# Attention block: reordered score, transpose and value steps, with the last head pair's steps moved inside the output projection

A Trainium2 kernel in Tile, reviewed for correctness before it was run.

## The reference

~~~python
import jax, jax.numpy as jnp
from jax import lax
import numpy as np
D_MODEL = 1024
BATCH = 1
SEQ = 256
DEPTH = 2
CHUNK = 64
N_MIXERS = 2
N_SB_LAYERS = (DEPTH + 1) // 2
N_RG_LAYERS = DEPTH // 2
SB_HEADS = 16
SB_HEAD_DIM = D_MODEL // SB_HEADS
Q_BLOCK = 128
RG_WIDTH = D_MODEL
RG_BLOCKS = 16
RG_BLOCK_DIM = RG_WIDTH // RG_BLOCKS
RG_CONV = 4
RG_C = 8.0
D_FF = 4 * D_MODEL
EPS = 1e-6
def rms_norm(x, g):
    xf = x.astype(jnp.float32)
    y = xf * lax.rsqrt(jnp.mean(xf * xf, axis=-1, keepdims=True) + EPS)
    return (y * g.astype(jnp.float32)).astype(x.dtype)
def stick_breaking_attention(h, w_qkv, w_o):
    B, S, _ = h.shape
    qkv = (h @ w_qkv).reshape(B, S, 3, SB_HEADS, SB_HEAD_DIM)
    q = qkv[:, :, 0].transpose(0, 2, 1, 3)
    k = qkv[:, :, 1].transpose(0, 2, 1, 3)
    v = qkv[:, :, 2].transpose(0, 2, 1, 3)
    scale = SB_HEAD_DIM ** -0.5
    outs = []
    for start in range(0, S, Q_BLOCK):
        end = start + Q_BLOCK
        qb = q[:, :, start:end]
        kb = k[:, :, :end]
        vb = v[:, :, :end]
        z = jnp.einsum('bhqd,bhkd->bhqk', qb, kb).astype(jnp.float32) * scale
        q_pos = start + jnp.arange(Q_BLOCK)[:, None]
        k_pos = jnp.arange(end)[None, :]
        mask = k_pos < q_pos
        log_keep = jnp.where(mask, jax.nn.log_sigmoid(-z), 0.0)
        after = lax.cumsum(log_keep, axis=3, reverse=True) - log_keep
        w = jnp.where(mask, jnp.exp(jax.nn.log_sigmoid(z) + after), 0.0)
        outs.append(jnp.einsum('bhqk,bhkd->bhqd', w.astype(vb.dtype), vb))
    o = jnp.concatenate(outs, axis=2).transpose(0, 2, 1, 3).reshape(B, S, D_MODEL)
    return o @ w_o
def causal_depthwise_conv(x, w, b):
    S = x.shape[1]
    xp = jnp.pad(x, ((0, 0), (RG_CONV - 1, 0), (0, 0)))
    y = b
    for tap in range(RG_CONV):
        y = y + xp[:, tap:tap + S] * w[tap]
    return y
def lru_combine(e1, e2):
    a1, b1 = e1
    a2, b2 = e2
    return a1 * a2, a2 * b1 + b2
def rglru_block(h, w_in, conv_w, conv_b, w_a, b_a, w_x, b_x, lam, w_o):
    B, S, _ = h.shape
    proj = h @ w_in
    gate = jax.nn.gelu(proj[..., :RG_WIDTH])
    xc = causal_depthwise_conv(proj[..., RG_WIDTH:], conv_w, conv_b)
    xh = xc.reshape(B, S, RG_BLOCKS, RG_BLOCK_DIM)
    r = jax.nn.sigmoid(jnp.einsum('bshi,hij->bshj', xh, w_a).reshape(B, S, RG_WIDTH) + b_a)
    i = jax.nn.sigmoid(jnp.einsum('bshi,hij->bshj', xh, w_x).reshape(B, S, RG_WIDTH) + b_x)
    log_a = (-RG_C * r.astype(jnp.float32)) * jax.nn.softplus(-lam.astype(jnp.float32))
    a = jnp.exp(log_a)
    mult = jnp.sqrt(-jnp.expm1(2.0 * log_a))
    bterm = mult * (i * xc).astype(jnp.float32)
    _, hs = lax.associative_scan(lru_combine, (a, bterm), axis=1)
    y = hs.astype(h.dtype) * gate
    return y @ w_o
def squared_relu_mlp(h, w1, w2):
    u = jax.nn.relu(h @ w1)
    return (u * u) @ w2
def first_inputs(seed: int = 0) -> dict:
    key = jax.random.key(seed)
    ks = jax.random.split(key, 20)
    f32 = jnp.float32
    res_scale = (2.0 * DEPTH) ** -0.5
    x = jax.random.normal(ks[0], (BATCH, SEQ, D_MODEL), f32)
    norm_mix = 1.0 + 0.02 * jax.random.normal(ks[1], (DEPTH, D_MODEL), f32)
    norm_mlp = 1.0 + 0.02 * jax.random.normal(ks[2], (DEPTH, D_MODEL), f32)
    mlp_w1 = jax.random.normal(ks[3], (DEPTH, D_MODEL, D_FF), f32) * D_MODEL ** -0.5
    mlp_w2 = jax.random.normal(ks[4], (DEPTH, D_FF, D_MODEL), f32) * (D_FF ** -0.5 * res_scale)
    sb_w_qkv = jax.random.normal(ks[5], (N_SB_LAYERS, D_MODEL, 3 * D_MODEL), f32) * D_MODEL ** -0.5
    sb_w_o = jax.random.normal(ks[6], (N_SB_LAYERS, D_MODEL, D_MODEL), f32) * (D_MODEL ** -0.5 * res_scale)
    rg_w_in = jax.random.normal(ks[7], (N_RG_LAYERS, D_MODEL, 2 * RG_WIDTH), f32) * D_MODEL ** -0.5
    rg_conv_w = jax.random.normal(ks[8], (N_RG_LAYERS, RG_CONV, RG_WIDTH), f32) * RG_CONV ** -0.5
    rg_conv_b = 0.01 * jax.random.normal(ks[9], (N_RG_LAYERS, RG_WIDTH), f32)
    rg_w_a = jax.random.normal(ks[10], (N_RG_LAYERS, RG_BLOCKS, RG_BLOCK_DIM, RG_BLOCK_DIM), f32) * RG_BLOCK_DIM ** -0.5
    rg_b_a = 0.01 * jax.random.normal(ks[11], (N_RG_LAYERS, RG_WIDTH), f32)
    rg_w_x = jax.random.normal(ks[12], (N_RG_LAYERS, RG_BLOCKS, RG_BLOCK_DIM, RG_BLOCK_DIM), f32) * RG_BLOCK_DIM ** -0.5
    rg_b_x = 0.01 * jax.random.normal(ks[13], (N_RG_LAYERS, RG_WIDTH), f32)
    u = jax.random.uniform(ks[14], (N_RG_LAYERS, RG_WIDTH), f32, 0.9, 0.999)
    s = u ** (1.0 / RG_C)
    rg_lambda = jnp.log(s) - jnp.log1p(-s)
    rg_w_o = jax.random.normal(ks[15], (N_RG_LAYERS, RG_WIDTH, D_MODEL), f32) * (RG_WIDTH ** -0.5 * res_scale)
    norm_final = 1.0 + 0.02 * jax.random.normal(ks[16], (D_MODEL,), f32)
    return {'x': x, 'norm_mix': norm_mix, 'norm_mlp': norm_mlp, 'mlp_w1': mlp_w1, 'mlp_w2': mlp_w2,
            'sb_w_qkv': sb_w_qkv, 'sb_w_o': sb_w_o, 'rg_w_in': rg_w_in, 'rg_conv_w': rg_conv_w,
            'rg_conv_b': rg_conv_b, 'rg_w_a': rg_w_a, 'rg_b_a': rg_b_a, 'rg_w_x': rg_w_x,
            'rg_b_x': rg_b_x, 'rg_lambda': rg_lambda, 'rg_w_o': rg_w_o, 'norm_final': norm_final}
def first_block(x, norm_mix, norm_mlp, mlp_w1, mlp_w2, sb_w_qkv, sb_w_o, rg_w_in, rg_conv_w,
              rg_conv_b, rg_w_a, rg_b_a, rg_w_x, rg_b_x, rg_lambda, rg_w_o, norm_final):
    ia = 0
    ib = 0
    for layer in range(DEPTH):
        h = rms_norm(x, norm_mix[layer])
        if layer % N_MIXERS == 0:
            y = stick_breaking_attention(h, sb_w_qkv[ia], sb_w_o[ia])
            ia += 1
        else:
            y = rglru_block(h, rg_w_in[ib], rg_conv_w[ib], rg_conv_b[ib], rg_w_a[ib], rg_b_a[ib],
                            rg_w_x[ib], rg_b_x[ib], rg_lambda[ib], rg_w_o[ib])
            ib += 1
        x = x + y
        h = rms_norm(x, norm_mlp[layer])
        x = x + squared_relu_mlp(h, mlp_w1[layer], mlp_w2[layer])
    return rms_norm(x, norm_final)
DEPTH_2 = 1
N_META = 16
CONV_CH = 512
CONV_KERNEL = 31
RWKV_WIDTH = 512
RWKV_HEAD = 64
RWKV_HEADS = RWKV_WIDTH // RWKV_HEAD
RANK_W = 64
RANK_A = 64
RANK_G = 128
N_BRANCH = 2
SHIFT_TOTAL = 3 * RWKV_WIDTH + RANK_W + RANK_A + RANK_G
IN_SPLITS = [CONV_CH, 2 * CONV_CH, 2 * CONV_CH + SHIFT_TOTAL]
IN_TOTAL = 2 * CONV_CH + SHIFT_TOTAL + N_BRANCH * D_MODEL
RWKV_SPLITS = [RWKV_WIDTH, 2 * RWKV_WIDTH, 3 * RWKV_WIDTH, 3 * RWKV_WIDTH + RANK_W, 3 * RWKV_WIDTH + RANK_W + RANK_A]
PEER_HEADS = 8
PEER_NKEYS = 128
PEER_EXPERTS = PEER_NKEYS * PEER_NKEYS
PEER_DHALF = 128
PEER_TOPK = 16
TOK_BLOCK = 256
RMS_EPS = 1e-6
LN_EPS = 1e-5
GN_EPS = 64e-5
def rmsnorm(x, g):
    xf = x.astype(jnp.float32)
    y = xf * lax.rsqrt(jnp.mean(xf * xf, axis=-1, keepdims=True) + RMS_EPS)
    return (y * g.astype(jnp.float32)).astype(x.dtype)
def token_shift(z):
    return jnp.pad(z[:, :-1], ((0, 0), (1, 0), (0, 0)))
def conformer_conv(val, gate, conv_w, conv_b, ln_g, ln_b, w_out):
    u = val * jax.nn.sigmoid(gate)
    y = lax.conv_general_dilated(
        u, conv_w[:, None, :].astype(u.dtype), window_strides=(1,),
        padding=[(CONV_KERNEL - 1, 0)], dimension_numbers=('NWC', 'WIO', 'NWC'),
        feature_group_count=CONV_CH) + conv_b
    yf = y.astype(jnp.float32)
    mean = jnp.mean(yf, axis=-1, keepdims=True)
    var = jnp.mean(jnp.square(yf - mean), axis=-1, keepdims=True)
    yn = (yf - mean) * lax.rsqrt(var + LN_EPS) * ln_g + ln_b
    return jax.nn.silu(yn).astype(val.dtype) @ w_out
def wkv7_scan(r, decay, k, v, kk, a):
    def step(S, inp):
        r_t, w_t, k_t, v_t, kk_t, a_t = inp
        sa = jnp.einsum('bhvk,bhk->bhv', S, kk_t)
        S = (S * w_t[:, :, None, :]
             - sa[..., None] * (kk_t * a_t)[:, :, None, :]
             + v_t[..., None] * k_t[:, :, None, :])
        return S, jnp.einsum('bhvk,bhk->bhv', S, r_t)
    B, T, H, N = r.shape
    S0 = jnp.zeros((B, H, N, N), jnp.float32)
    xs = tuple(jnp.moveaxis(z, 1, 0) for z in (r, decay, k, v, kk, a))
    _, o = lax.scan(step, S0, xs)
    return jnp.moveaxis(o, 0, 1)
def rwkv7_mix(z, mu, w0, w_up, a0, a_up, g_up, k_k, k_a, r_k, gn_g, gn_b, w_out):
    B, T, _ = z.shape
    zf = z.astype(jnp.float32)
    zf = zf + (token_shift(zf) - zf) * mu
    r, k, v, lw, la, lg = jnp.split(zf, RWKV_SPLITS, axis=-1)
    w = -jax.nn.softplus(-(w0 + jnp.tanh(lw) @ w_up)) - 0.5
    decay = jnp.exp(-jnp.exp(w))
    a = jax.nn.sigmoid(a0 + la @ a_up)
    g = jax.nn.sigmoid(lg) @ g_up
    hd = lambda t: t.reshape(B, T, RWKV_HEADS, RWKV_HEAD)
    kk = hd(k * k_k)
    kk = kk * lax.rsqrt(jnp.maximum(jnp.sum(kk * kk, axis=-1, keepdims=True), 1e-24))
    k = k * (1.0 + (a - 1.0) * k_a)
    r_h, k_h, v_h, a_h = hd(r), hd(k), hd(v), hd(a)
    o = wkv7_scan(r_h, hd(decay), k_h, v_h, kk, a_h)
    mean = jnp.mean(o, axis=-1, keepdims=True)
    var = jnp.mean(jnp.square(o - mean), axis=-1, keepdims=True)
    o = ((o - mean) * lax.rsqrt(var + GN_EPS)).reshape(B, T, RWKV_WIDTH) * gn_g + gn_b
    bonus = jnp.sum(r_h * k_h * r_k, axis=-1, keepdims=True) * v_h
    o = (o + bonus.reshape(B, T, RWKV_WIDTH)) * g
    return o.astype(z.dtype) @ w_out
def peer_ffn(x, w_q, sub_keys, expert_u, expert_v):
    B, T, D = x.shape
    n_tok = B * T
    n_blocks = -(-n_tok // TOK_BLOCK)
    pad = n_blocks * TOK_BLOCK - n_tok
    xt = jnp.pad(x.reshape(n_tok, D), ((0, pad), (0, 0))).reshape(n_blocks, TOK_BLOCK, D)
    K = PEER_TOPK
    def block(xb):
        q = (xb @ w_q).reshape(TOK_BLOCK, PEER_HEADS, 2, PEER_DHALF)
        s = jnp.einsum('thcd,hcnd->thcn', q, sub_keys).astype(jnp.float32)
        top_s, top_i = lax.top_k(s, K)
        cand = top_s[:, :, 0, :, None] + top_s[:, :, 1, None, :]
        best_s, best_c = lax.top_k(cand.reshape(TOK_BLOCK, PEER_HEADS, K * K), K)
        i1 = jnp.take_along_axis(top_i[:, :, 0], best_c // K, axis=-1)
        i2 = jnp.take_along_axis(top_i[:, :, 1], best_c % K, axis=-1)
        e = (i1 * PEER_NKEYS + i2).reshape(TOK_BLOCK, PEER_HEADS * K)
        gate = jax.nn.softmax(best_s, axis=-1).reshape(TOK_BLOCK, PEER_HEADS * K)
        u = expert_u[e]
        act = jax.nn.gelu(jnp.einsum('td,ted->te', xb, u), approximate=False)
        coef = (gate * act.astype(jnp.float32)).astype(xb.dtype)
        return jnp.einsum('te,ted->td', coef, expert_v[e])
    y = lax.map(block, xt)
    return y.reshape(n_blocks * TOK_BLOCK, D)[:n_tok].reshape(B, T, D)
def second_inputs(seed: int = 0) -> dict:
    key = jax.random.key(seed)
    ks = jax.random.split(key, 32)
    f32 = jnp.float32
    L = DEPTH_2
    D = D_MODEL
    def nrm(k, shape, s):
        return jax.random.normal(k, shape, f32) * s
    return {
        "x": nrm(ks[0], (BATCH, SEQ, D), 1.0),
        "meta_tokens": nrm(ks[1], (N_META, D), 1.0),
        "g_mix": 1.0 + nrm(ks[2], (L, D), 0.01),
        "w_in": nrm(ks[3], (L, D, IN_TOTAL), D ** -0.5),
        "conv_w": nrm(ks[4], (L, CONV_KERNEL, CONV_CH), CONV_KERNEL ** -0.5),
        "conv_b": nrm(ks[5], (L, CONV_CH), 0.01),
        "conv_ln_g": 1.0 + nrm(ks[6], (L, CONV_CH), 0.01),
        "conv_ln_b": nrm(ks[7], (L, CONV_CH), 0.01),
        "w_conv_out": nrm(ks[8], (L, CONV_CH, D), CONV_CH ** -0.5),
        "mu_shift": jax.random.uniform(ks[9], (L, SHIFT_TOTAL), f32),
        "w0": jax.random.uniform(ks[10], (L, RWKV_WIDTH), f32, -6.0, -1.0),
        "w_up": nrm(ks[11], (L, RANK_W, RWKV_WIDTH), 0.1 * RANK_W ** -0.5),
        "a0": nrm(ks[12], (L, RWKV_WIDTH), 0.1),
        "a_up": nrm(ks[13], (L, RANK_A, RWKV_WIDTH), 0.1 * RANK_A ** -0.5),
        "g_up": nrm(ks[14], (L, RANK_G, RWKV_WIDTH), RANK_G ** -0.5),
        "k_k": 0.85 + nrm(ks[15], (L, RWKV_WIDTH), 0.02),
        "k_a": 1.0 + nrm(ks[16], (L, RWKV_WIDTH), 0.02),
        "r_k": nrm(ks[17], (L, RWKV_HEADS, RWKV_HEAD), 0.1),
        "gn_g": 1.0 + nrm(ks[18], (L, RWKV_WIDTH), 0.01),
        "gn_b": nrm(ks[19], (L, RWKV_WIDTH), 0.01),
        "w_rwkv_out": nrm(ks[20], (L, RWKV_WIDTH, D), RWKV_WIDTH ** -0.5),
        "w_o": nrm(ks[21], (L, D, D), D ** -0.5),
        "g_ffn": 1.0 + nrm(ks[22], (L, D), 0.01),
        "w_q": nrm(ks[23], (L, D, PEER_HEADS * 2 * PEER_DHALF), D ** -0.5),
        "sub_keys": nrm(ks[24], (L, PEER_HEADS, 2, PEER_NKEYS, PEER_DHALF), PEER_DHALF ** -0.5),
        "expert_u": nrm(ks[25], (L, PEER_EXPERTS, D), D ** -0.5),
        "expert_v": nrm(ks[26], (L, PEER_EXPERTS, D), PEER_HEADS ** -0.5),
        "g_final": 1.0 + nrm(ks[27], (D,), 0.01),
    }
def second_block(x, meta_tokens, g_mix, w_in, conv_w, conv_b, conv_ln_g, conv_ln_b, w_conv_out,
              mu_shift, w0, w_up, a0, a_up, g_up, k_k, k_a, r_k, gn_g, gn_b, w_rwkv_out,
              w_o, g_ffn, w_q, sub_keys, expert_u, expert_v, g_final):
    B = x.shape[0]
    meta = jnp.broadcast_to(meta_tokens[None].astype(x.dtype), (B, N_META, D_MODEL))
    h = jnp.concatenate([meta, x], axis=1)
    for l in range(DEPTH_2):
        z = rmsnorm(h, g_mix[l]) @ w_in[l]
        conv_val, conv_gate, rwkv_in, gate_logits = jnp.split(z, IN_SPLITS, axis=-1)
        y_a = conformer_conv(conv_val, conv_gate, conv_w[l], conv_b[l], conv_ln_g[l], conv_ln_b[l], w_conv_out[l])
        y_b = rwkv7_mix(rwkv_in, mu_shift[l], w0[l], w_up[l], a0[l], a_up[l], g_up[l],
                        k_k[l], k_a[l], r_k[l], gn_g[l], gn_b[l], w_rwkv_out[l])
        gate_a, gate_b = jnp.split(jax.nn.sigmoid(gate_logits), N_BRANCH, axis=-1)
        h = h + (gate_a * y_a + gate_b * y_b) @ w_o[l]
        h = h + peer_ffn(rmsnorm(h, g_ffn[l]), w_q[l], sub_keys[l], expert_u[l], expert_v[l])
    return rmsnorm(h, g_final)[:, N_META:]
def setup_inputs(seed=0):
    out = dict(first_inputs(seed))
    for name, value in second_inputs(seed + 1).items():
        if name != "x":
            out[name + "_2"] = value
    return out
def reference(
    x, norm_mix, norm_mlp, mlp_w1, mlp_w2, sb_w_qkv, sb_w_o, rg_w_in, rg_conv_w, rg_conv_b,
    rg_w_a, rg_b_a, rg_w_x, rg_b_x, rg_lambda, rg_w_o, norm_final, meta_tokens_2, g_mix_2,
    w_in_2, conv_w_2, conv_b_2, conv_ln_g_2, conv_ln_b_2, w_conv_out_2, mu_shift_2, w0_2,
    w_up_2, a0_2, a_up_2, g_up_2, k_k_2, k_a_2, r_k_2, gn_g_2, gn_b_2, w_rwkv_out_2, w_o_2,
    g_ffn_2, w_q_2, sub_keys_2, expert_u_2, expert_v_2, g_final_2,
):
    x = first_block(
        x, norm_mix, norm_mlp, mlp_w1, mlp_w2, sb_w_qkv, sb_w_o, rg_w_in, rg_conv_w, rg_conv_b,
        rg_w_a, rg_b_a, rg_w_x, rg_b_x, rg_lambda, rg_w_o, norm_final,
    )
    return second_block(
        x, meta_tokens_2, g_mix_2, w_in_2, conv_w_2, conv_b_2, conv_ln_g_2, conv_ln_b_2,
        w_conv_out_2, mu_shift_2, w0_2, w_up_2, a0_2, a_up_2, g_up_2, k_k_2, k_a_2, r_k_2,
        gn_g_2, gn_b_2, w_rwkv_out_2, w_o_2, g_ffn_2, w_q_2, sub_keys_2, expert_u_2, expert_v_2,
        g_final_2,
    )
_drawn_inputs = setup_inputs
def setup_inputs(seed=0):
    import zlib
    import numpy as np
    out = dict(_drawn_inputs(seed))
    spreads = {}
    factors = {'rg_conv_b': 2.675,
     'rg_b_a': 53.542,
     'rg_b_x': 25.585,
     'g_mix_2': 3.629,
     'conv_b_2': 28.884,
     'conv_ln_g_2': 40.568,
     'conv_ln_b_2': 43.136,
     'w_up_2': 6.665,
     'k_k_2': 18.789,
     'k_a_2': 3.194,
     'gn_g_2': 49.368,
     'gn_b_2': 47.184,
     'g_ffn_2': 25.792,
     'g_final_2': 31.603}
    for name, (base, spread) in spreads.items():
        noise = np.random.default_rng([zlib.crc32(name.encode()), seed]).standard_normal(out[name].shape)
        drawn = base * np.exp(spread * noise) if base else spread * noise
        out[name] = __import__('jax').numpy.asarray(drawn.astype(out[name].dtype))
    for name, factor in factors.items():
        out[name] = (out[name] * factor).astype(out[name].dtype)
    return out
~~~

## The kernel before

This version passed the check below.

Parts that the change does not touch are left out, as marked.

~~~python
import math
from contextlib import ExitStack, nullcontext, nullcontext
import numpy as np
import concourse.bass as bass
import concourse.tile as tile
from concourse import mybir
from concourse._compat import with_exitstack
from concourse.masks import make_identity
F32 = mybir.dt.float32
F32R = mybir.dt.float32r
BF16 = mybir.dt.bfloat16
U32 = mybir.dt.uint32
AF = mybir.ActivationFunctionType
ALU = mybir.AluOpType
AX = mybir.AxisListType
PSUM = bass.MemoryType.PSUM
D = 1024
T = 256
DC = 8
EPS = 1e-6
LN_EPS = 1e-5
GN_EPS = 64e-5
W2_ORDER = ([20, 21] + list(range(12, 16)) + [j for i in range(4) for j in (4 + i, i)]
            + [8, 16, 9, 17, 10, 18, 11, 19] + list(range(22, 38)))
RG_ORDER = list(range(8, 16)) + list(range(8))
RG_MORE = 3
N_MORE = 4
EARLY = 8
N_RAW = 2
PE_MORE = 3
PE_RAW = 1
U_TOP = 60
STEPS = (3, 3, 2, 3)
U_LAG = 3
NEG = -1.0e30
CN_AT = 13
GN_AT = 11
HALVES = {("w_in2", j) for j in W2_ORDER[22:]}
_COLS = {}
def _col_table():
    off = 0
    for name, n in (
        ("norm_mix0", 8), ("norm_mix1", 8), ("norm_mlp0", 8), ("norm_mlp1", 8),
        ("rg_conv_w", 32), ("rg_conv_b", 8), ("rg_b_a", 8), ("rg_b_x", 8), ("rg_lambda", 8),
        ("g_mix", 8), ("conv_w", 124), ("conv_b", 4), ("ln_g", 4), ("ln_b", 4),
# ... lines 46 to 51 left out
N_COLS = _col_table()
PLAIN = {("w_in2", j) for j in W2_ORDER[6:10] + W2_ORDER[16:30]}
class Stream:
# ... lines 55 to 68 left out
    def _dma(self, upto):
        while self.n_dma < min(upto, len(self.tiles)):
# ... lines 71 to 77 left out
            t = pool.tile([128, 1024], F32, name=f"wraw{i}", tag="wraw")
# ... lines 79 to 82 left out
    def _split(self, upto, load=True):
        nc = self.nc
        while self.n_split < min(upto, len(self.tiles)):
# ... lines 86 to 98 left out
            hi = pool.tile([128, 1024], F32R, name=f"whi{i}", tag="whi")
            lo = pool.tile([128, 1024], F32R, name=f"wlo{i}", tag="wlo")
# ... lines 101 to 104 left out
    def more(self, pool, n, bufs, first, last):
        for i in range(self.index.get(first, 0), self.index[last]):
            self.extra[i] = (pool, n, bufs)
        self.ahead += n - 1
    def more_raw(self, pool, n, first, last):
        for i in range(max(self.index.get(first, 0), self.n_dma), self.index[last]):
            self.raw_extra[i] = (pool, n)
        self.raw_ahead += n
# ... lines 113 to 125 left out
    def get_raw(self, key):
# ... lines 127 to 131 left out
        return self.raw.pop(i)
    def get(self, key):
        i = self.n_get
        assert self.tiles[i][0] == key, (self.tiles[i][0], key)
# ... lines 136 to 138 left out
class Rows:
    def __init__(self, pool):
        self.pool = pool
    def tile(self, shape, dt, **kw):
# ... lines 143 to 145 left out
        if m == n:
            return self.pool.tile(list(shape), dt, **kw)
        t = self.pool.tile([shape[0], m], dt, **kw)[:, 0:n]
# ... lines 149 to 154 left out
def fused_kernel(ctx, tc, A, out, dbg=None, stop=None, start2=False):
# ... lines 156 to 159 left out
    def pool(es, name, bufs=1, rows=True, **kw):
        p = es.enter_context(tc.tile_pool(name=name, bufs=bufs, reuse_waits="tile", **kw))
        return Rows(p) if rows and "space" not in kw else p
    def gap(es, n, **kw):
        es.enter_context(tc.tile_pool(name="gap", bufs=1, **kw)).tile([128, n // 4], F32, name="gap")
# ... lines 165 to 177 left out
    def bank(name, shape=(128, 512)):
        return ps.tile(list(shape), F32, name=name, tag="g")
    def ybank(i, name, shape=(128, 512)):
        return psy.tile(list(shape), F32, name=name, tag=f"y{i}")
# ... lines 182 to 188 left out
    for hp in range(8):
        tiles.append((("wq", hp), A["w_qk"][hp]))
        tiles.append((("wk", hp), A["w_qk"][8 + hp]))
    add("sb_wo", A["sb_wo"], 8)
    def add_mlp(l):
        for f in range(35):
# ... lines 195 to 221 left out
    xT = cp.tile([128, DC, T], F32, name="xT")
    meta = cp.tile([128, DC, 16], F32, name="meta")
    cols = cp.tile([128, N_COLS], F32, name="cols")
    warm = cp.tile([128, 2], F32, name="warm")
# ... lines 226 to 235 left out
    ident = cp.tile([128, 128], F32, name="ident")
    make_identity(nc, ident)
    mhalf = cp.tile([128, 2], F32, name="mhalf")
    nc.vector.memset(mhalf, -0.5)
    ones = cp.tile([128, 2], F32, name="ones")
    nc.vector.memset(ones, 1.0)
    iota = cp.tile([128, 128], F32, name="iota")
    nc.gpsimd.iota(iota, pattern=[[1, 128]], base=0, channel_multiplier=0,
                   allow_small_or_imprecise_dtypes=True)
    REAL = slice(16, 272)
    ALLT = slice(0, 272)
    TOK = slice(0, T)
    nc.gpsimd.dma_start(meta, A["metaT"])
    hp1 = pool(ex, "hp1", side="right")
    h1 = tuple(hp1.tile([128, DC, T], F32R, name=n) for n in ("h1_hi", "h1_lo"))
    def second_rows():
        hp2 = pool(eh, "hp2")
        return tuple(hp2.tile([128, DC, 272], F32R, name=n) for n in ("h2_hi", "h2_lo"))
# ... lines 254 to 260 left out
    def sum_sq(pl, src, n, halves):
        sq = [pl.tile([128, 4 + q, n], F32, name="msq", tag=f"msq{q}") for q in range(2)]
        sums = [pl.tile([128, n], F32, name="msum", tag=f"msum{q}") for q in range(halves)]
# ... lines 264 to 272 left out
    def rms(pl, sums, n, tag):
# ... lines 274 to 281 left out
        ms = pl.tile([128, 2], F32, name="ms", tag=f"ms{tag}")
# ... lines 283 to 285 left out
    def rsqrt(pl, ms, m, nt, tag):
        r = pl.tile([128, 2], F32, name="rstd", tag=f"rstd{tag}")
# ... lines 288 to 297 left out
    small = cp.tile([128, 5, 8], F32, name="small")
# ... lines 299 to 333 left out
    def drain(kd, after):
# ... lines 335 to 340 left out
        return tc.issue_after(last.ins)
    def product(n, operand, finish, name, hold=3, drains=(), kd=None):
        ys = ybanks(name)
        held = []
        for k in range(n):
            if k == n - hold:
                st.pause(hold)
            w, a_hi, a_lo = operand(k)
            if k < n - hold:
                with drain(kd, mm) if k in drains else nullcontext():
# ... lines 351 to 360 left out
    def start(h, pls, keys, cs, after):
        pw = []
        st.resume()
        for p, key in zip(pls, keys):
            if after is None:
                pw.append((p, st.get(key)))
            else:
                with tc.issue_after(after.ins):
                    pw.append((p, st.get(key)))
        mm_T2(8, *h, cs, *pw)
        return pw
    def add_x(b, y):
        s = slice(2 * b, 2 * b + 2)
        nc.vector.tensor_tensor(xT[:, s], y, xT[:, s], op=ALU.add)
    def then_h(g, h, cs):
        def f(b, y):
            add_x(b, y)
# ... lines 378 to 381 left out
    def attention():
        h_hi, h_lo = h1
        with ExitStack() as es:
            ap = pool(es, "attn")
            wk = pool(es, "attn_w", 3)
            mask = ap.tile([128, 384], F32, name="mask")
# ... lines 388 to 392 left out
            ends = ap.tile([128, 2, 386], F32, name="ends")
# ... lines 394 to 397 left out
            for i in range(2):
                kp = ap.tile([128, 2, 386], F32, name=f"keep{i}")
                nc.gpsimd.memset(kp[:, :, 128:129], 0.0)
                nc.gpsimd.memset(kp[:, :, 385:386], 0.0)
                keeps.append(kp)
            yv = ybanks("yv", (128, 512))
            for dc in range(8):
                split_g(h_hi[:, dc], h_lo[:, dc], xT[:, dc], col("norm_mix0", dc))
                if dc == 5:
                    sums = sum_sq(ap, xT, T, 1)
                hi, lo = st.get(("wv", dc))
                for tt in range(2):
                    s = slice(tt * 128, (tt + 1) * 128)
                    for a, w in ((h_hi, hi), (h_hi, lo), (h_lo, hi)):
                        for h in range(2):
                            nc.tensor.matmul(yv[2 * tt + h], a[:, dc, s],
                                             w[:, h * 512:(h + 1) * 512],
                                             start=(dc == 0 and a is h_hi and w is hi),
                                             stop=(dc == 7 and a is h_lo))
            rb = ap.tile([128, T], F32, name="rb")
            v = ap.tile([128, 2, D], F32, name="v")
            o_hi = ap.tile([128, DC, T], F32R, name="o_hi")
            o_lo = ap.tile([128, DC, T], F32R, name="o_lo")
            state = {}
            pqk = {}
            def qk_mm(hp, nm):
                p = pqk[hp, nm] = bank("qk", (128, T))
                mm_T(p, st.get((nm, hp)), 0, 8, *h1, TOK)
            def qk(hp):
                if hp == 0:
                    rs = rms(ap, sums, T, 0)
                    qk_mm(0, "wq")
                    qk_mm(0, "wk")
                    to_rows(rb, rs, T)
                    for tt in range(2):
                        for h in range(2):
                            nc.scalar.activation(v[:, tt, h * 512:(h + 1) * 512], yv[2 * tt + h],
                                                 AF.Copy, scale=rs[:, tt:tt + 1])
                state[hp] = []
                for nm in ("wq", "wk"):
                    if (hp, nm) not in pqk:
                        qk_mm(hp, nm)
                    t = wk.tile([128, T], F32, name=nm + "T")
                    nc.vector.tensor_tensor(t, pqk.pop((hp, nm)), rb, op=ALU.mult)
                    state[hp].append(t)
            def score(hp):
                qT, kT = state[hp]
                z = [ybank(e, "z") for e in range(2)]
                for e in range(2):
                    r = slice(64 * e, 64 * e + 64)
                    nc.tensor.matmul(z[e][:, 0:128], qT[r, 0:128], kT[r, 0:128],
                                     start=True, stop=True)
                    nc.tensor.matmul(z[e][:, 128:384], qT[r, 128:256], kT[r, :],
                                     start=True, stop=True)
                zm = wk.tile([128, 2, 384], F32, name="zm")
                for e in range(2):
                    nc.vector.tensor_tensor(zm[:, e], z[e][:, 0:384], mask, op=ALU.add)
                sig = wk.tile([128, 2, 384], F32, name="sig")
                kp = keeps[hp % 2]
                nc.scalar.activation(kp[:, :, 0:128], zm[:, :, 0:128], AF.Sigmoid, scale=-0.125)
                nc.scalar.activation(kp[:, :, 129:385], zm[:, :, 128:384], AF.Sigmoid, scale=-0.125)
                nc.scalar.activation(sig, zm, AF.Sigmoid, scale=0.125)
                prod = wk.tile([128, 2, 386], F32, name="prod")
                kf = kp.rearrange("p a b -> p (a b)")
                ef = ends.rearrange("p a b -> p (a b)")
                pf = prod.rearrange("p a b -> p (a b)")
                nc.vector.tensor_tensor_scan(pf[:, ::-1], kf[:, ::-1], ef[:, ::-1], 1.0,
                                             op0=ALU.mult, op1=ALU.add)
                nc.vector.tensor_tensor(sig[:, :, 0:128], sig[:, :, 0:128], prod[:, :, 1:129],
                                        op=ALU.mult)
                nc.vector.tensor_tensor(sig[:, :, 128:384], sig[:, :, 128:384],
                                        prod[:, :, 130:386], op=ALU.mult)
                state[hp] = sig
            def turn(hp):
                sig = state.pop(hp)
                wT = wk.tile([128, 2, 384], F32, name="wT")
                pw = [ybank(2 + e, "pw") for e in range(2)]
                for e in range(2):
                    for i in range(3):
                        nc.tensor.transpose(pw[e][:, i * 128:(i + 1) * 128],
                                            sig[:, e, i * 128:(i + 1) * 128], ident)
                for e in range(2):
                    nc.scalar.activation(wT[:, e], pw[e][:, 0:384], AF.Copy)
                state[hp] = wT
            def pv(hp):
                wT = state.pop(hp)
                po = bank("po", (128, T))
                for e in range(2):
                    r = slice(64 * e, 64 * e + 64)
                    vs = slice((2 * hp + e) * 64, (2 * hp + e + 1) * 64)
                    nc.tensor.matmul(po[r, 0:256], v[:, 0, vs], wT[:, e, 0:256],
                                     start=True, stop=False, skip_group_check=True)
                    nc.tensor.matmul(po[r, 128:256], v[:, 1, vs], wT[:, e, 256:384],
                                     start=False, stop=True, skip_group_check=True)
                nc.scalar.activation(o_hi[:, hp], po, AF.Copy)
                nc.vector.tensor_tensor(o_lo[:, hp], po, o_hi[:, hp].bitcast(F32),
                                        op=ALU.subtract)
            qk(0)
            for hp in range(1, 11):
                if hp < 8:
                    qk(hp)
                if hp >= 3:
                    turn(hp - 3)
                if 2 <= hp < 10:
                    score(hp - 2)
                if hp >= 3:
                    pv(hp - 3)
            return product(8, lambda k: (st.get(("sb_wo", k)), o_hi[:, k], o_lo[:, k]),
                    then_h(col("norm_mlp0", 0, 8), h1, TOK), "yo")
    def mlp(l, finish, aside, after):
        with ExitStack() as es:
            ap = pool(es, f"mlp{l}")
            wk = pool(es, f"mlp_w{l}", 3)
            rb = ap.tile([128, T], F32, name="rb")
            sq, norm = {}, {}
            def square(f, p):
                r = wk.tile([128, T], F32, name="r")
                nc.scalar.activation(r, p, AF.Relu)
                s = wk.tile([128, T], F32, name="s")
                nc.vector.scalar_tensor_tensor(s, p, 0.0, r, op0=ALU.max, op1=ALU.mult)
                hi = wk.tile([128, T], F32R, name="s_hi", bufs=5)
                lo = wk.tile([128, T], F32R, name="s_lo", bufs=5)
                split_sb(hi, lo, s)
                sq[f] = (hi, lo)
            def up(f):
                p = bank("pu", (128, T))
                mm_T(p, st.get(("w1", l, f)), 0, 8, *h1, TOK)
                square(f, p)
            def operand(f):
                if f == 0:
                    pw = start(h1, [bank("pu", (128, T)) for _ in range(2)],
                               [("w1", l, i) for i in range(2)], TOK, after)
                    for i in range(2):
                        square(i, pw[i][0])
                    up(2)
                if f == 2:
                    norm["s"] = sum_sq(ap, xT, T, 1)
                if f == 4:
                    rs = norm["r"] = rms(ap, norm["s"], T, 0)
                    nc.vector.tensor_tensor(rs, rs, rs, op=ALU.mult)
                if f == 6:
                    to_rows(rb, norm["r"], T)
                if f >= 8:
                    next(aside, None)
                if f + 3 < 32:
                    up(f + 3)
                return (st.get(("w2", l, f)),) + sq.pop(f)
            def fin(b, y):
                t = wk.tile([128, 2, T], F32, name="yt")
                nc.vector.tensor_tensor(t, y, rb[:, None, :].to_broadcast([128, 2, T]),
                                        op=ALU.mult)
                return finish(b, t)
            return product(32, operand, fin, "ym")
    def rglru(finish, after, ey):
        with ExitStack() as es:
            ap = pool(es, "rg")
            wk = pool(es, "rg_w", 2)
            pw = start(h1, [ybank(i, "pj", (128, T)) for i in range(2)],
                       [("rg_in", 8 + i) for i in range(2)], TOK, after)
            sums = sum_sq(ap, xT, T, 2)
            rb = ap.tile([128, T], F32, name="rb")
            for j in (2, 3):
                pw.append((ybank(j, "pj", (128, T)), st.get(("rg_in", 8 + j))))
                mm_T(*pw[j], 0, 8, *h1, TOK)
                if j == 2:
                    rs = rms(ap, sums, T, 0)
            st.less(RG_MORE)
            ey.close()
            lp = pool(es, "rg_l", side="right")
            to_rows(rb, rs, T)
            bd = {}
            for nm in ("rg_wa", "rg_wx"):
                t = ap.tile([128, 8, 128], F32, name=nm)
                nc.gpsimd.memset(t, 0.0)
                for e in range(2):
                    nc.scalar.dma_start(t[64 * e:64 * e + 64, :, 64 * e:64 * e + 64],
                                        A[nm][:, e].rearrange("j p c -> p j c"))
                bd[nm] = t
            xp = []
            for i in range(2):
                t = ap.tile([128, 3 + T], F32, name=f"xp{i}")
                nc.gpsimd.memset(t[:, 0:3], 0.0)
                xp.append(t)
            xc = ap.tile([128, 8, T], F32, name="xc")
            rt = ap.tile([128, 8, T], F32, name="rt")
            it = ap.tile([128, 8, T], F32, name="it")
            gate = ap.tile([128, 8, T], F32, name="gate")
            def conv(j):
                if j < 4:
                    p = pw[j][0]
                else:
                    p = bank("pj", (128, T))
                    mm_T(p, st.get(("rg_in", 8 + j)), 0, 8, *h1, TOK)
                t = xp[j % 2]
                nc.vector.tensor_tensor(t[:, 3:], p, rb, op=ALU.mult)
                nc.scalar.activation(xc[:, j], t[:, 3:], AF.Identity, bias=col("rg_conv_b", j),
                                     scale=col("rg_conv_w", 24 + j))
                for tap in range(3):
                    nc.vector.scalar_tensor_tensor(xc[:, j], t[:, tap:tap + T],
                                                   col("rg_conv_w", tap * 8 + j), xc[:, j],
                                                   op0=ALU.mult, op1=ALU.add)
            at = lp.tile([128, 8, T], F32, name="at")
            tg = lp.tile([128, 8, T], F32, name="tg")
            def gates(j):
                for nm, dst, bias in (("rg_wa", rt, "rg_b_a"), ("rg_wx", it, "rg_b_x")):
# ... lines 603 to 608 left out
            def gate_mm(j):
                p = bank("pg", (128, T))
                mm_T(p, st.get(("rg_in", j)), 0, 8, *h1, TOK)
                nc.vector.tensor_tensor(gate[:, j], p, rb, op=ALU.mult)
            lag = {5: (0,), 6: (1, 2), 7: (3, 4), 8: (5, 6, 7)}
            for j in range(9):
                if j < 8:
                    conv(j)
                else:
                    gate_mm(j - 8)
                for i in lag.get(j, ()):
                    last = gates(i)
            with tc.issue_after(last.ins):
# ... lines 622 to 634 left out
            y_hi = lp.tile([128, 8, T], F32R, name="y_hi")
            y_lo = lp.tile([128, 8, T], F32R, name="y_lo")
# ... lines 637 to 639 left out
            for j in range(9):
# ... lines 641 to 645 left out
                if j >= 1:
                    state(j - 1)
                    gated(j - 1)
            def operand(j):
                return st.get(("rg_wo", j)), y_hi[:, j], y_lo[:, j]
            return product(8, operand, finish, "yr")
    def mixers_setup(op, h2, res):
        h_hi, h_lo = h2
        NT = 272
        sc = op.tile([128, NT], F32, name="sc")
        h_f = op.tile([128, DC, NT], F32, name="h_f")
        m2 = op.tile([128, 2, 64], F32, name="m2")
# ... lines 658 to 665 left out
        lm = op.tile([128, 5, 32], F32, name="lm")
        i32 = op.tile([128, 32], F32, name="i32")
        with ExitStack() as e2:
            tp = pool(e2, "mx_c", side="right")
            iop = tp.tile([128, 32], U32, name="iop")
            ioj = tp.tile([128, 32], U32, name="ioj")
            xr = tp.tile([128, 32], U32, name="xr")
            sh = tp.tile([128, 32], U32, name="sh")
            gt = tp.tile([128, 32], F32, name="gt")
# ... lines 675 to 689 left out
        bones = op.tile([128, 128], F32, name="bones")
        bmean = op.tile([128, 128], F32, name="bmean")
        omean = op.tile([128, 128], F32, name="omean")
# ... lines 693 to 699 left out
        sel = op.tile([128, 4, 8], F32, name="sel")
# ... lines 701 to 704 left out
        selT = op.tile([8, 4, 128], F32, name="selT")
# ... lines 706 to 710 left out
        waup = op.tile([128, 512], F32, name="waup")
        nc.gpsimd.dma_start(waup[0:64], A["w_up"])
        nc.gpsimd.dma_start(waup[64:128], A["a_up"])
        gup = op.tile([128, 512], F32, name="gup")
        nc.gpsimd.dma_start(gup, A["g_up"])
        yield
        og = op.tile([128, DC, 2], F32, name="og")
# ... lines 718 to 721 left out
        omu = op.tile([128, 14], F32, name="omu")
# ... lines 723 to 733 left out
    def mixers(gg, h2, es, setup, after):
        h_hi, h_lo = h2
        NT = 272
# ... lines 737 to 743 left out
        with ExitStack() as e2:
            nk = pool(e2, "mx_n")
            prow = ybank(0, "prow", (2, T))
            for q in range(4):
                sq = nk.tile([128, 2, T], F32, name="sq", tag=f"sq{q}")
# ... lines 749 to 752 left out
            row = nk.tile([2, T], F32, name="row")
            with tc.issue_after(nc.scalar.activation(row, prow, AF.Copy).ins):
                nc.scalar.activation(warm, warm, AF.Sigmoid)
            early[12] = (bank("pz", (128, NT)), st.get(("w_in2", 12)))
            mm_T(*early[12], 0, 8, h_hi, h_lo, ALLT)
            pcol = ybank(1, "pcol", (128, 2, 2))
# ... lines 759 to 761 left out
            ms = nk.tile([128, 2], F32, name="ms")
# ... lines 763 to 766 left out
            else:
                q = nk.tile([128, 2], F32, name="q")
                nc.vector.tensor_tensor(q, r1, r1, op=ALU.mult)
                ms2 = nk.tile([128, 2], F32, name="ms2")
# ... lines 771 to 775 left out
                r1b = op.tile([128, T], F32, name="r1b")
            for j in (13, 14, 15):
                early[j] = (bank("pz", (128, NT)), st.get(("w_in2", j)))
                mm_T(*early[j], 0, 8, h_hi, h_lo, ALLT)
                if j == 13 and not start2:
# ... lines 781 to 785 left out
        def mm_F(p, blk, cs):
            if ("w_in2", blk) not in PLAIN:
                mm_T(p, st.get(("w_in2", blk)), 0, 8, h_hi, h_lo, cs)
                return
            w = st.get_raw(("w_in2", blk))
# ... lines 791 to 793 left out
        g_sb = op.tile([128, 4, T], F32, name="g_sb")
        zps = []
        for i in range(2):
            t = op.tile([128, 1 + NT], F32, name=f"zp{i}")
# ... lines 798 to 802 left out
        sg65 = ap.tile([128, 4, 5, 65], F32, name="sg65", tag="sg_iw")
        cs = ap.tile([128, 4, 5, 65], F32, name="cs")
        wx = ap.tile([128, 4, 5, 65], F32, name="wx")
        aT = ap.tile([128, 4, 320], F32, name="aT")
        kT = ap.tile([128, 4, 320], F32, name="kT")
        kk = ap.tile([128, 4, 320], F32, name="kk")
        QK = ap.tile([128, 5, 4, 2, 64], F32, name="QK")
        omka = ap.tile([128, 4], F32, name="omka")
# ... lines 811 to 832 left out
        z20 = ap.tile([128, NT], F32, name="z20")
        z21 = ap.tile([128, NT], F32, name="z21")
# ... lines 835 to 857 left out
        UC = o2.tile([128, 5, 4, 2, 64], F32, name="UC")
        PRB = [o2.tile([128, 5, 4, 2, 64], F32, name=f"PRB{e}") for e in range(2)]
        QN = o2.tile([128, 4, 4, 128], F32, name="QN")
        vd = o2.tile([128, 4, 5, 2, 64], F32, name="vd")
        bon = o2.tile([128, 4, T], F32, name="bon")
        cu = o2.tile([128, 4, 286], F32, name="cu")
        cy = o2.tile([128, 4, T], F32, name="cy")
        wc = o2.tile([128, 4, 5], F32, name="wc")
# ... lines 866 to 871 left out
        iw = ap.tile([128, 4, 5, 64], F32, name="iw", tag="sg_iw")
        nc.scalar.activation(iw, cs[:, :, :, 1:65], AF.Exp, scale=ke)
        pss = ybank(3, "pss", (8, 320))
        for hp in range(4):
            sq = wk.tile([128, 320], F32, name="sq", tag="t320")
            nc.scalar.activation(sq, kk[:, hp], AF.Square)
            nc.tensor.matmul(pss, sel[:, hp], sq, start=(hp == 0), stop=(hp == 3))
        rn = ap.tile([8, 320], F32, name="rn")
# ... lines 880 to 888 left out
        for j in range(4):
            sgs = wk.tile([128, NT], F32, name="sgc", tag="zd")
# ... lines 891 to 899 left out
        for hp in range(4):
            fk = wk.tile([128, 320], F32, name="fk", tag="t320")
# ... lines 902 to 906 left out
            for e in range(2):
                r = slice(64 * e, 64 * e + 64)
                c5 = lambda t: t[r, hp].rearrange("p (c t) -> p c t", c=5)
                nc.vector.tensor_tensor(QK[r, :, hp, e, :], c5(aT), iw[r, hp], op=ALU.mult)
                nc.vector.tensor_tensor(QK[r, :, hp, 1 - e, :], c5(kT), iw[r, hp], op=ALU.mult)
                nc.vector.tensor_tensor(PRB[e][r, :, hp, 0, :], c5(kk), wx[r, hp, :, 0:64],
                                        op=ALU.mult)
        for hp in range(4):
            rT = wk.tile([128, 320], F32, name="rT")
# ... lines 916 to 922 left out
            vT = wk.tile([128, 320], F32, name="vT")
# ... lines 924 to 928 left out
            rk = wk.tile([128, T], F32, name="rk", tag="t320")
# ... lines 930 to 959 left out
        gates = gp.tile([128, 16, T], F32, name="gates")
# ... lines 961 to 965 left out
        SV = [bp.tile([128, 5, 4, 64], F32, name=f"SV{e}") for e in range(2)]
        SAV = [bp.tile([128, 5, 4, 64], F32, name=f"SAV{e}") for e in range(2)]
        X = bp.tile([128, 5, 4, 64], F32, name="X")
# ... lines 969 to 975 left out
        HALF = [slice(0, 64), slice(64, 128)]
# ... lines 977 to 980 left out
        Q = [(slice(32 * q, 32 * q + 32), slice(32 * (q % 2), 32 * (q % 2) + 32))
             for q in range(4)]
        def inverse(c):
            shp = [128, 4, 32]
            U = UC[:, c, :, 0, :]
            XD = wk.tile(shp, F32, name="XD")
            V = wk.tile(shp, F32, name="V")
            lmb = lambda m: lm[:, m][:, None, :].to_broadcast(shp)
            for r, cs in Q:
                nc.scalar.activation(V[r], U[r, :, cs], AF.Copy)
# ... lines 991 to 993 left out
            for m in range(1, last + 1):
# ... lines 995 to 999 left out
                t1 = wk.tile(shp, F32, name="T1")
# ... lines 1001 to 1015 left out
            t1 = wk.tile(shp, F32, name="T1")
# ... lines 1017 to 1037 left out
        def recur(c):
# ... lines 1039 to 1043 left out
            G = wk.tile([128, 4, 64], F32, name="G", bufs=1)
            nc.scalar.activation(G, pG, AF.Copy)
            yield
            pS = rb("pSA", (128, 4, 64))
            mm_heads(pS, lambda r, hp: X[r, c, hp], lambda r, hp: G[r, hp])
            nc.scalar.activation(SAV[0][0:64, c], pS[0:64], AF.Copy)
            nc.vector.tensor_copy(SAV[1][64:128, c], pS[64:128])
            yield
            if c < 4:
# ... lines 1053 to 1057 left out
                for e in range(2):
                    r = HALF[e]
                    t = wk.tile([128, 4, 64], F32, name="Sn", bufs=2)
# ... lines 1061 to 1092 left out
        for tap in range(30):
            for b in range(2):
                js = (2 * b, 2 * b + 1)
                if tap % 2 and tap >= EARLY:
                    ct = cp.tile([128, 2, T], F32, name="ct")
# ... lines 1098 to 1113 left out
        sqc = fp.tile([128, 4, T], F32, name="sqc")
        a_hi = fp.tile([128, 4, T], F32R, name="a_hi")
        a_lo = fp.tile([128, 4, T], F32R, name="a_lo")
# ... lines 1117 to 1123 left out
        rn = fp.tile([8, T], F32, name="rn2")
        nc.vector.tensor_scalar(rn, pss, 1.0 / 64, GN_EPS, op0=ALU.mult, op1=ALU.add)
        pt = ybank(3, "pt", (128, 2, 8))
        rc = fp.tile([128, 2, 8], F32, name="rc")
# ... lines 1128 to 1135 left out
        b_hi = fp.tile([128, 4, T], F32R, name="b_hi")
        b_lo = fp.tile([128, 4, T], F32R, name="b_lo")
# ... lines 1138 to 1150 left out
        def conformer():
# ... lines 1152 to 1162 left out
            var = fp.tile([128, 2], F32, name="var")
# ... lines 1164 to 1190 left out
        s_hi = fp.tile([128, DC, T], F32R, name="s_hi")
        s_lo = fp.tile([128, DC, T], F32R, name="s_lo")
        sm = h_f[:, :, 0:T]
        for i in range(4):
            w = st.get(("w_ro", i))
            for b in range(2):
                p = bank("pyb", (128, T))
                mm_T(p, w, b, 4, b_hi, b_lo, TOK)
                blk = 2 * i + b
                nc.vector.tensor_tensor(sm[:, blk], gates[:, 8 + blk], p, op=ALU.mult)
        for i in range(4):
            w = st.get(("w_co", i))
            for b in range(2):
                p = bank("pya", (128, T))
                mm_T(p, w, b, 4, a_hi, a_lo, TOK)
                blk = 2 * i + b
                nc.vector.tensor_tensor(gates[:, blk], gates[:, blk], p, op=ALU.mult)
                nc.vector.tensor_tensor(sm[:, blk], sm[:, blk], gates[:, blk], op=ALU.add)
                split_sb(s_hi[:, blk], s_lo[:, blk], sm[:, blk])
        after = product(8, lambda k: (st.get(("w_o2", k)), s_hi[:, k], s_lo[:, k]),
                        then_h(col("g_ffn", 0, 8), rows_q(h2), TOK), "yw")
        es.close()
        return after
# ... lines 1214 to 1216 left out
    def peer(h2, after):
# ... lines 1218 to 1221 left out
        H = dp.tile([64, 128, 2, T], F32, name="H")
        x_d = dp.tile([128, DC, T], F32, name="x_d")
# ... lines 1224 to 1226 left out
        iT = rp.tile([128, T // 4, 2, 2, 2], BF16, name="iT")
        gT = rp.tile([128, T // 4, 2, 3, 2], BF16, name="gT")
        iorep = rp.tile([128, 128, 2], BF16, name="iorep")
        nc.vector.tensor_copy(iorep, iota[:, :, None].to_broadcast([128, 128, 2]))
        kd = rp.tile([128, 4], BF16, name="kd")
        nc.gpsimd.memset(kd, 0.0)
        p_hi = rp.tile([128, DC, T], F32R, name="p_hi")
        p_lo = rp.tile([128, DC, T], F32R, name="p_lo")
# ... lines 1235 to 1239 left out
        pw = start(h2, [ybank(2 + i, "pq", (128, T)) for i in range(2)],
                   [("w_q", i) for i in range(2)], TOK, after)
        sums = sum_sq(zp, xT, T, 2)
        rb = zp.tile([128, T], F32, name="rb")
        for i in (2, 3):
            pw.append((bank("pq", (128, T)), st.get(("w_q", i))))
            mm_T(*pw[i], 0, 8, h_hi, h_lo, TOK)
            if i == 2:
                rs = rms(zp, sums, T, 0)
        to_rows(rb, rs, T)
        subk = zp.tile([128, 16, 128], F32, name="subk")
        nc.gpsimd.dma_start(subk, A["subk"])
        S = zp.tile([128, 2, 16, 128], F32, name="S")
        qTs, psc = {}, {}
        for hc in range(18):
            if hc < 16:
                if hc < 4:
                    p = pw[hc][0]
                else:
                    p = bank("pq", (128, T))
                    mm_T(p, st.get(("w_q", hc)), 0, 8, h_hi, h_lo, TOK)
                qTs[hc] = sw.tile([128, T], F32, name="qT")
                nc.scalar.activation(qTs[hc], p, AF.Copy)
                if hc < DC:
                    t = sw.tile([128, T], F32, name="xg")
# ... lines 1265 to 1280 left out
        def mk(n, a, dt=F32):
            def one(i, name):
                return zp.tile([128, a, n // a], dt, name=f"{name}{i}")
# ... lines 1284 to 1292 left out
        scr = [zp.tile([128, 256], F32, name=f"scr{i}") for i in range(4)]
        cand = [zp.tile([128, 2048], F32, name=f"cand{i}") for i in range(2)]
        smx = [zp.tile([128, 16], F32, name=f"smx{i}") for i in range(2)]
        eqm = zp.tile([128, 8, 16, 16], BF16, name="eqm")
        io16 = zp.tile([128, 16, 16], BF16, name="io16")
        nc.vector.tensor_copy(io16, iota[:, 0:16, None].to_broadcast([128, 16, 16]))
        LOW = -3.0e38
# ... lines 1300 to 1309 left out
        def select():
# ... lines 1311 to 1359 left out
            for tt in range(2):
# ... lines 1361 to 1369 left out
                s = slice(tt * 32, (tt + 1) * 32)
                pairs = lambda a: a.rearrange("p (g b t) -> p g b t", b=2, t=2)
                nc.vector.tensor_copy(iT[:, s, 0], pairs(p[:, 0]))
                nc.vector.tensor_copy(iT[:, s, 1], pairs(p[:, 1]))
# ... lines 1374 to 1380 left out
        def gates(G):
            flat = lambda a: a.rearrange("p a b v t -> p (a b) v t")
            for g in range(0, T // 4, 2):
                ops = []
                for q in (g, g + 1):
                    eq = ow.tile([128, 2, 2, 128, 2], BF16, name="eq", bufs=3)
                    ob = ow.tile([128, 2, 3, 128, 2], BF16, name="ob")
# ... lines 1388 to 1407 left out
        def combine(i):
            if i % 2 == 0:
                hl[0] = cw.tile([128, 2, T], F32, name="hl")
                nc.sync.dma_start(hl[0], H[i // 2])
            c = cw.tile([128, T], F32, name="c")
# ... lines 1413 to 1417 left out
        for i in range(128):
            p = bank("pu", (128, T))
            w = st.get(("u", i))
            with drain(kd, mm) if i in (2, 36) else nullcontext():
                mm = mm_T(p, w, 0, 8, p_hi, p_lo, TOK)
            hs = h_out[(i // 2) % 4]
            acts.append(nc.scalar.activation(hs[:, i % 2], p, AF.Gelu))
# ... lines 1425 to 1430 left out
            for _ in range(STEPS[i % len(STEPS)]):
# ... lines 1432 to 1438 left out
                if r == "done":
# ... lines 1440 to 1443 left out
                    G = pool(es, "pe_l").tile([128, 128, T], F32, name="G")
                    ge = gates(G)
                    assert i == U_TOP
        nc.sync.dma_start(xT, x_d)
        def operand(i):
            c = c0 if i == 0 else combine(i)
            hi, lo = p_hi[:, i % DC], p_lo[:, i % DC]
            split_sb(hi, lo, c)
            return st.get(("v", i)), hi, lo
        psum = bank("psum", (128, 4))
        sums = []
# ... lines 1455 to 1459 left out
        def fin(b, y):
            add_x(b, y)
            sb = slice(2 * b, 2 * b + 2)
            sq = cw.tile([128, 2, T], F32, name="hl")
            nc.scalar.activation(sq, xT[:, sb], AF.Square)
            sm = cw.tile([128, T], F32, name="c")
# ... lines 1466 to 1469 left out
            if b >= 1:
                add_sums(b - 1)
        product(128, operand, fin, "yp", drains=(3, 40), kd=kd)
        add_sums(3)
        ms = cw.tile([128, 2], F32, name="ms")
# ... lines 1475 to 1487 left out
    with ExitStack() as eg:
        setup = []
        nc.vector.tensor_tensor(gg, col("norm_final", 0, 8), col("g_mix", 0, 8), op=ALU.mult)
        if not start2:
# ... lines 1492 to 1496 left out
            st.more(wpool(ey, "whl_y", RG_MORE, side="right"), RG_MORE, 0, ("rg_in", 8),
                    ("rg_in", 12))
            after = mlp(0, then_h(col("norm_mix1", 0, 8), h1, TOK), decay_rates(), after)
            dbg("mlp0", xT)
            if stop == "mlp0":
                return
            after = rglru(then_h(col("norm_mlp1", 0, 8), h1, TOK), after, ey)
            dbg("rg", xT)
            if stop == "rg":
# ... lines 1506 to 1508 left out
            op = pool(em, "mx")
            after = mlp(1, then_h(gg, h2, REAL), mixers_setup(op, h2, setup), after)
            dbg("mlp1", xT)
            if stop == "mlp1":
# ... lines 1513 to 1533 left out
def layout(i):
    f = lambda n: np.asarray(i[n])
    r = {}
    r["xT"] = f("x")[0].T.reshape(DC, 128, T).transpose(1, 0, 2)
# ... lines 1538 to 1540 left out
    r["w_v"] = np.ascontiguousarray(qkv[:, 2048:]).reshape(8, 128, 1024)
    r["sb_wo"] = f("sb_w_o")[0].reshape(8, 128, 1024)
    r["w1"] = np.stack([_wst(w) for w in f("mlp_w1")])
    r["w2"] = f("mlp_w2").reshape(2, 32, 128, 1024)
# ... lines 1545 to 1560 left out
    src = {
        "norm_mix0": f("norm_mix")[0], "norm_mix1": f("norm_mix")[1],
        "norm_mlp0": f("norm_mlp")[0], "norm_mlp1": f("norm_mlp")[1],
        "rg_conv_w": f("rg_conv_w")[0], "rg_conv_b": f("rg_conv_b")[0],
        "rg_b_a": f("rg_b_a")[0], "rg_b_x": f("rg_b_x")[0], "rg_lambda": f("rg_lambda")[0],
# ... lines 1566 to 1576 left out
def kernel(**inputs):
# ... lines 1578 to 1581 left out
    aps = {n: nc.dram_tensor(f"in_{n}_dram", a.shape, mybir.dt.from_np(a.dtype),
                             kind="ExternalInput").ap() for n, a in arrays.items()}
    out = nc.dram_tensor("out_0_dram", (128, DC, T), F32, kind="ExternalOutput").ap()
# ... lines 1585 to 1590 left out
~~~

## The change

The change shortens the tail of the software pipeline in the attention block. Within a trip, each head pair's score step is now issued before the transpose and value steps of the pair before it. The last pair's `turn(7)` and `pv(7)` move into the `operand` callback of the output projection, at `k == 2` and `k == 3`. TensorE can then run the first projection products while ScalarE and VectorE finish the sigmoids and the scan of the last pair.

~~~diff
--- before.py
+++ after.py
@@ -492,19 +492,23 @@
                 nc.scalar.activation(o_hi[:, hp], po, AF.Copy)
                 nc.vector.tensor_tensor(o_lo[:, hp], po, o_hi[:, hp].bitcast(F32),
                                         op=ALU.subtract)
             qk(0)
-            for hp in range(1, 11):
+            for hp in range(1, 10):
                 if hp < 8:
                     qk(hp)
-                if hp >= 3:
-                    turn(hp - 3)
                 if 2 <= hp < 10:
                     score(hp - 2)
-                if hp >= 3:
+                if 3 <= hp < 10:
+                    turn(hp - 3)
                     pv(hp - 3)
-            return product(8, lambda k: (st.get(("sb_wo", k)), o_hi[:, k], o_lo[:, k]),
-                    then_h(col("norm_mlp0", 0, 8), h1, TOK), "yo")
+            def operand(k):
+                if k == 2:
+                    turn(7)
+                if k == 3:
+                    pv(7)
+                return st.get(("sb_wo", k)), o_hi[:, k], o_lo[:, k]
+            return product(8, operand, then_h(col("norm_mlp0", 0, 8), h1, TOK), "yo")
     def mlp(l, finish, aside, after):
         with ExitStack() as es:
             ap = pool(es, f"mlp{l}")
             wk = pool(es, f"mlp_w{l}", 3)
~~~

## The check

The check is the build for the chip, then a run in the instruction-level simulator with its race detector on. The run must end, and the outputs must be finite and agree with the reference within bounds. The ways it can end:

A. it passes
B. a data race: two accesses to the same memory (SBUF, PSUM or DRAM) that nothing orders, a PSUM bank conflict among them
C. a semaphore race: a wait that different increments can meet, or an increment or clear that is not ordered with a wait and can change what the wait sees
D. deadlock or hang: instructions wait on each other for ever, whether the build finds the cycle, the simulator stops, or the run times out
E. NaN or inf turns up in an output or on the way
F. wrong values: finite, but they differ from the reference by more than the check allows
G. a read of memory that was never written or still holds another tile's data, or an access out of bounds
H. the build refuses the kernel: no space, an operand or instruction that the hardware rules do not allow, or a check of the builder such as low-precision accumulation
I. the chip stops the program with an error

## The review, before the run

**Coverage of the loop.** With `range(1, 10)`, `qk` runs for pairs 1 to 7 (`qk(0)` comes earlier) and `score(hp - 2)` covers 0 to 7. `turn` and `pv` cover 0 to 6 in the loop, and pair 7 is done in `operand`. Every step runs once per pair. `state[hp]` goes q/k list, `sig`, `wT` in that order, and `score(7)` at `hp == 9` precedes `turn(7)`. Safe.

**`keeps`, `ends` and the `wk` tiles.** `kp = keeps[hp % 2]` is written by score h and score h+2, and its only reader is the scan inside score, so the swap with `turn` does not touch it. `wk` has three buffers. At most two `sig` tiles are live, because `turn(h)` now follows `score(h + 1)` directly. Safe.

**Weight stream.** All `wq`/`wk` tiles are taken by `hp == 7`, and `sb_wo` is taken in order k = 0..7. `turn` and `pv` take no weights, so the key assertion in `get` holds.

**o_hi / o_lo.** `operand(k)` returns slices k. Slices 0 to 6 are written in the loop. Slice 7 is written by `pv(7)` at k = 3, before `operand(7)` returns it. Program order gives a correct read-after-write dependency.

**PSUM tag g.** `pv(7)` takes `bank("po", ...)`. Its readers are the ScalarE copy and the VectorE subtraction, neither of which needs the projection to finish, so the slot comes free. Safe.

**PSUM tags y0..y3: least trust.** `product` begins with `ys = ybanks(name)`, the four accumulators on tags y0 to y3. The projection output is 8 blocks of 128 × 256 fp32, which is 4 banks of 512 columns, so it fills all four.

With `n = 8` and `hold = 3`, the branch `if k < n - hold` multiplies directly for k = 0 to 4. The accumulators of y2 and y3 are therefore first written at k = 0 and stay live until k = 7 has been added and the finish callback has read them.

At k = 2, `turn(7)` executes `pw = [ybank(2 + e, "pw") for e in range(2)]`. That asks for new tiles on tags y2 and y3 and transposes into them.

How many slots does each tag have? `ybank` passes no `bufs`, so all four tags take the pool's count. The Trainium skill's page "PSUM — Partial Sum Buffer" gives 8 banks of 2 KiB per partition, and each y tile is a full bank. Two buffers per tag would use all 8 and leave none for tag g, so the count must be 1.

The order of needs is then:
- `pw` on y2 needs the slot held by `ys[2]`.
- `ys[2]` is released only after all its accessors, including the k = 7 matmuls and the finish read.
- The k = 7 matmuls read `o_hi[:, 7]`, written by `pv(7)`.
- `pv(7)` reads `wT`, copied from the `pw` tiles of `turn(7)`.

This is a closed cycle, and y3 closes the same one. Reordering cannot break it: tiles of one tag are first written in code order, and `ys[2]` is first written at k = 0.

Before the change, `turn(7)` ran at `hp == 10`, before `product`, so its `pw` was released ahead of the accumulators. The other visible callbacks, such as `up(f + 3)` in the MLP, use `bank(...)` on tag g and never a y tag.

**What could rescue it.** The body of the direct branch is left out. The cycle would vanish only if y2 and y3 were not written until after k = 2. That would mean holding the early weights as well, while the code holds only the last three (`st.pause(hold)`).

**Race or corruption instead?** Tile will not give `pw` a slot that still belongs to `ys[2]`, so no bank conflict, stale read or overwritten partial sum is reached. Scheduling stops first, at build time.

**Numerics.** The arithmetic is unchanged and only the order of issue moves.

Chances: A 4%, B 1%, C 0.5%, D 91%, E 0.5%, F 1%, G 0.5%, H 1%, I 0.5%.

Forecast: D

## The result

The version deadlocked.

~~~text
DeadlockException: Deadlock detected!
Tile pw_1242 (needed by I-1244, InstMatmult from kernel.py::477) is waiting for a slot of tag 'y2' of pool 'psy' (bufs=1); all of that tag's slots are held by yo2_1179.
Tile pw_1243 (needed by I-1247, InstMatmult from kernel.py::477) is waiting for a slot of tag 'y3' of pool 'psy' (bufs=1); all of that tag's slots are held by yo3_1180.
Tile wraw39_1473 (needed by I-1474, InstDMACopy from kernel.py::80) is waiting for a slot of tag 'wraw' of pool 'wraw_x' (bufs=2); all of that tag's slots are held by wraw34_1211, wraw37_1319.
Tile wraw40_1479 (needed by I-1480, InstDMACopy from kernel.py::80) is waiting for a slot of tag 'wraw' of pool 'wraw_p' (bufs=3); all of that tag's slots are held by wraw35_1252, wraw36_1289, wraw38_1467.
Tile whi38_1493 (needed by I-1495, InstActivation from kernel.py::102) is waiting for a slot of tag 'whi' of pool 'whl_x' (bufs=4); all of that tag's slots are held by whi31_1254, whi33_1321, whi34_1469, whi36_1481.
If the tiles on a line above must be live at the same time, raise bufs= for their tag or give some of them another tag.
  line 1589, in kernel: with tile.TileContext(nc) as tc:
~~~

## The repair

A later version passed the same check. Against the failing version:

~~~diff
--- before.py
+++ after.py
@@ -465,19 +465,20 @@
                                              op0=ALU.mult, op1=ALU.add)
                 nc.vector.tensor_tensor(sig[:, :, 0:128], sig[:, :, 0:128], prod[:, :, 1:129],
                                         op=ALU.mult)
                 nc.vector.tensor_tensor(sig[:, :, 128:384], sig[:, :, 128:384],
                                         prod[:, :, 130:386], op=ALU.mult)
                 state[hp] = sig
             def turn(hp):
                 sig = state.pop(hp)
                 wT = wk.tile([128, 2, 384], F32, name="wT")
-                pw = [ybank(2 + e, "pw") for e in range(2)]
+                pw = [bank("pw", (128, 512)) if hp == 7 else ybank(2 + e, "pw")
+                      for e in range(2)]
                 for e in range(2):
                     for i in range(3):
                         nc.tensor.transpose(pw[e][:, i * 128:(i + 1) * 128],
                                             sig[:, e, i * 128:(i + 1) * 128], ident)
                 for e in range(2):
                     nc.scalar.activation(wT[:, e], pw[e][:, 0:384], AF.Copy)
                 state[hp] = wT
             def pv(hp):
                 wT = state.pop(hp)
~~~

## Why

**The holder comes first in code order.** `product` opens with `ys = ybanks(name)`, and the name here is `"yo"`. These are the four accumulators of the output projection. The report shows two of them, `yo2_1179` and `yo3_1180`, holding the only slots of tags `y2` and `y3` in pool `psy (bufs=1)`.

**The waiter comes later.** The new callback runs `turn(7)` when `k == 2`, and `turn` executes `pw = [ybank(2 + e, "pw") for e in range(2)]`. These are new tiles on the same two tags: `pw_1242` and `pw_1243`. The instruction named for both is `kernel.py::477`, the `nc.tensor.transpose` line.

The numbers confirm that this is pair 7. The turns of pairs 0 to 6 stand in the loop, before `product` makes its tiles, while 1242 and 1243 come after 1179 and 1180. I-1244 and I-1247 are three apart, which fits the three transposes per `e`.

**The cycle.** The slot of `y2` comes free only when the last access to `yo2` is done, including the k = 7 products and the finish callback's read. The k = 7 products read `o_hi[:, 7]` and `o_lo[:, 7]`, which `pv(7)` writes at `k == 3`. `pv(7)` reads `wT`, which `turn(7)` copies out of `pw`. So `pw` waits for `yo2`, and `yo2` waits for work that needs `pw`. Tag `y3` closes the same loop. In the version before, `turn(7)` ran at `hp == 10`, ahead of `product`, so `pw` had been copied out and could release the slots.

**The other three lines.** The waits on `wraw` and `whi` are best read as consequences. The weight stream runs ahead of TensorE and fills its pools. Its `whi` tiles would be released by products that stand in or behind the blocked projection, and `wraw38_1467` by a split that waits for a `whi` slot. The stream's code is largely left out, so this is an inference. The report's advice to raise `bufs=` applies to the first two lines at most; more weight slots would not break the cycle.

**The repair.** One statement changes: for `hp == 7` the two `pw` tiles come from `bank("pw", (128, 512))`, tag `g` of pool `ps`. That is a different tag from the accumulators, so the slot `turn(7)` needs no longer depends on the projection ending. In `turn` and `pv`, the readers of tag `g` tiles are copies and a subtraction that do not need the projection to finish. This is a cure: the tiles that must be live together now have separate banks, and the early start of the projection is kept.

The other pairs keep `ybank(2 + e, "pw")`, which is correct because they run before `product`. The explicit shape `(128, 512)` is the default of `bank`, so it plays no part. The swap of `score` and `turn` inside the loop is kept by the repair and had no part in the fault. The `range(1, 10)` is kept too; it drops the trip in which `turn(7)` used to run ahead of `product`.

**Not settled.** The slot count of tag `g` is not shown; the pass shows that it suffices. No timing is shown, so whether the reordering pays is open. Moving `turn(7)` back in front of `product` should also remove the cycle, at the cost of part of the overlap (not run).

## On a chip

The kernel is refused while it is scheduled, so no program from this version reaches a chip. If the same banks were assigned by hand, the transposes would overwrite columns of partial sums still being accumulated; the Trainium skill's page "PSUM — Partial Sum Buffer" says that one group clearing another's accumulation bits gives wrong numbers and no error, and that a ScalarE read of a bank while TensorE writes the same quadrant raises a collision error (not run).

## The review in hindsight

The review was right, and the deciding step was asking which tag `turn(7)` takes at its new place: "That asks for new tiles on tags y2 and y3 and transposes into them." It then followed the data from `pw` through `wT` and `pv(7)` to `o_hi[:, 7]` and back to the accumulators, which is the cycle the tool reported on both tags.

Three steps rested on lines left out, and all were argued from evidence. That `ybanks` takes the tags `y0` to `y3` was argued from the size of the output, and the report confirms it for `y2` and `y3`. The slot count was derived from the eight banks and the existence of tag g, and the report confirms `bufs=1`. The first write of the accumulators at k = 0 was inferred from `if k < n - hold`. The report shows that `yo2` and `yo3` did take their slots ahead of `pw`, though not at which trip.

The review said nothing of the weight pools backing up behind the cycle, which fill the other three lines of the report. That does not affect the verdict, since those waits do not make the cycle.

## What to carry to other kernels

When a step moves into a callback that runs inside an accumulation, list the PSUM tags the step takes and compare them with the tags the accumulators hold until the end. If a tag with one slot is on both lists, the accumulators are first written before the step, and their last products need the step's result, the build will find a deadlock. Give the moved step a tag whose slots are released independently. In a report with several waiting tiles, look first for the pair where the holder's release needs the waiter's result, before adding slots elsewhere.
